# project_out: one ScalarE copy and one VectorE subtraction for the high/low split of left operands 0 and 1, through new strided SBUF views

A Trainium2 kernel in raw Bass, reviewed for correctness before it was run.

## The reference

~~~python
import math
import jax, jax.numpy as jnp
from jax import lax
import numpy as np
D_MODEL = 1024
BATCH = 1
SEQ = 4096
DEPTH = 2
N_MIXERS = 2
N_SSM_LAYERS = (DEPTH + 1) // 2
N_CONV_LAYERS = DEPTH // 2
SSM_WIDTH = D_MODEL
SSM_GROUP = 16
SSM_GROUPS = SSM_WIDTH // SSM_GROUP
SSM_STATE = 64
SSM_CHUNK = 128
DT_MIN = 0.001
DT_MAX = 0.1
CONV_WIDTH = D_MODEL
CONV_K = 3
N_GROUPS = 4
EXPERTS_PER_GROUP = 8
N_EXPERTS = N_GROUPS * EXPERTS_PER_GROUP
TOP_K = 2
D_EXPERT = D_MODEL // 2
RMS_EPS = 1e-6
kernel_name = 'hybrid_s5_shortconv_hier_moe'
def rmsnorm(x, g):
    x32 = x.astype(jnp.float32)
    y = x32 * lax.rsqrt(jnp.mean(x32 * x32, axis=-1, keepdims=True) + RMS_EPS)
    return (y * g.astype(jnp.float32)).astype(x.dtype)
def modulate(h, shift, scale):
    return h * (1 + scale[:, None, :]) + shift[:, None, :]
def _complex_affine_combine(e1, e2):
    a1r, a1i, b1r, b1i = e1
    a2r, a2i, b2r, b2i = e2
    return (a2r * a1r - a2i * a1i,
            a2r * a1i + a2i * a1r,
            a2r * b1r - a2i * b1i + b2r,
            a2r * b1i + a2i * b1r + b2i)
def s5_mixer(h, w_in, lam_re, lam_im, log_dt, b_re, b_im, c_re, c_im, d_skip, w_glu):
    f32 = jnp.float32
    bsz, seq, _ = h.shape
    u = (h @ w_in).astype(f32)
    lr, li = lam_re.astype(f32), lam_im.astype(f32)
    dt = jnp.exp(log_dt.astype(f32))[:, None]
    mag = jnp.exp(lr * dt)
    ab_re = mag * jnp.cos(li * dt)
    ab_im = mag * jnp.sin(li * dt)
    den = lr * lr + li * li
    cf_re = ((ab_re - 1) * lr + ab_im * li) / den
    cf_im = (ab_im * lr - (ab_re - 1) * li) / den
    br, bi = b_re.astype(f32), b_im.astype(f32)
    bb_re = cf_re[..., None] * br - cf_im[..., None] * bi
    bb_im = cf_re[..., None] * bi + cf_im[..., None] * br
    cr, ci = c_re.astype(f32), c_im.astype(f32)
    n_chunks = seq // SSM_CHUNK
    uc = u.reshape(bsz, n_chunks, SSM_CHUNK, SSM_GROUPS, SSM_GROUP).transpose(1, 0, 2, 3, 4)
    blk_shape = (bsz, SSM_CHUNK, SSM_GROUPS, SSM_STATE)
    a_re = jnp.broadcast_to(ab_re, blk_shape)
    a_im = jnp.broadcast_to(ab_im, blk_shape)
    def chunk_step(carry, u_blk):
        h_re, h_im = carry
        bu_re = jnp.einsum('btgk,gpk->btgp', u_blk, bb_re)
        bu_im = jnp.einsum('btgk,gpk->btgp', u_blk, bb_im)
        A_re, A_im, S_re, S_im = lax.associative_scan(
            _complex_affine_combine, (a_re, a_im, bu_re, bu_im), axis=1)
        st_re = S_re + A_re * h_re[:, None] - A_im * h_im[:, None]
        st_im = S_im + A_re * h_im[:, None] + A_im * h_re[:, None]
        y = (jnp.einsum('btgp,gkp->btgk', st_re, cr)
             - jnp.einsum('btgp,gkp->btgk', st_im, ci))
        return (st_re[:, -1], st_im[:, -1]), y
    h0 = jnp.zeros((bsz, SSM_GROUPS, SSM_STATE), f32)
    _, ys = lax.scan(chunk_step, (h0, h0), uc)
    y = ys.transpose(1, 0, 2, 3, 4).reshape(bsz, seq, SSM_WIDTH) + d_skip.astype(f32) * u
    y = jax.nn.gelu(y).astype(h.dtype)
    val, gate = jnp.split(y @ w_glu, 2, axis=-1)
    return val * jax.nn.sigmoid(gate)
def short_conv_mixer(h, w_in, conv_w, w_out):
    b_g, c_g, v = jnp.split(h @ w_in, 3, axis=-1)
    u = c_g * v
    z = lax.conv_general_dilated(
        u, conv_w[:, None, :].astype(u.dtype), window_strides=(1,),
        padding=[(CONV_K - 1, 0)], dimension_numbers=('NWC', 'WIO', 'NWC'),
        feature_group_count=CONV_WIDTH)
    return (b_g * z) @ w_out
def hier_moe(h, wg, bg, we, be, w1, w3, w2):
    f32 = jnp.float32
    bsz, seq, d = h.shape
    T = bsz * seq
    hf = h.reshape(T, d)
    g_prob = jax.nn.softmax((hf @ wg).astype(f32) + bg.astype(f32), axis=-1)
    gp, gi = lax.top_k(g_prob, 1)
    e_logits = ((hf @ we).astype(f32) + be.astype(f32)).reshape(T, N_GROUPS, EXPERTS_PER_GROUP)
    e_sel = jnp.take_along_axis(e_logits, gi[:, :, None], axis=1)[:, 0]
    ev, ei = lax.top_k(e_sel, TOP_K)
    wts = gp * jax.nn.softmax(ev, axis=-1)
    eid = gi * EXPERTS_PER_GROUP + ei
    flat_e = eid.reshape(-1)
    order = jnp.argsort(flat_e)
    tok = order // TOP_K
    sizes = jnp.bincount(flat_e, length=N_EXPERTS).astype(jnp.int32)
    xs = hf[tok]
    a = lax.ragged_dot(xs, w1, sizes)
    b = lax.ragged_dot(xs, w3, sizes)
    o = lax.ragged_dot(jax.nn.silu(a) * b, w2, sizes)
    o = o * wts.reshape(-1)[order][:, None].astype(o.dtype)
    y = jnp.zeros_like(hf).at[tok].add(o)
    return y.reshape(bsz, seq, d)
def setup_inputs(seed: int = 0) -> dict:
    f32 = jnp.float32
    key = jax.random.key(seed)
    ks = jax.random.split(key, 32)
    def nrm(k, shape, scale):
        return jax.random.normal(k, shape, f32) * scale
    n_idx = jnp.arange(SSM_STATE, dtype=f32)
    ssm_shape = (N_SSM_LAYERS, SSM_GROUPS, SSM_STATE)
    return {
        'x': nrm(ks[0], (BATCH, SEQ, D_MODEL), 1.0),
        'c': nrm(ks[1], (BATCH, D_MODEL), 1.0),
        'ada_w': nrm(ks[2], (DEPTH, D_MODEL, 6 * D_MODEL), 0.1 * D_MODEL ** -0.5),
        'ada_b': nrm(ks[3], (DEPTH, 6 * D_MODEL), 0.02),
        'norm1_g': 1.0 + nrm(ks[4], (DEPTH, D_MODEL), 0.02),
        'norm2_g': 1.0 + nrm(ks[5], (DEPTH, D_MODEL), 0.02),
        'ssm_w_in': nrm(ks[6], (N_SSM_LAYERS, D_MODEL, SSM_WIDTH), D_MODEL ** -0.5),
        'ssm_lam_re': -0.5 + nrm(ks[7], ssm_shape, 0.01),
        'ssm_lam_im': math.pi * n_idx + nrm(ks[8], ssm_shape, 0.01),
        'ssm_log_dt': jax.random.uniform(ks[9], (N_SSM_LAYERS, SSM_GROUPS), f32,
                                         math.log(DT_MIN), math.log(DT_MAX)),
        'ssm_b_re': nrm(ks[10], (N_SSM_LAYERS, SSM_GROUPS, SSM_STATE, SSM_GROUP), (2 * SSM_GROUP) ** -0.5),
        'ssm_b_im': nrm(ks[11], (N_SSM_LAYERS, SSM_GROUPS, SSM_STATE, SSM_GROUP), (2 * SSM_GROUP) ** -0.5),
        'ssm_c_re': nrm(ks[12], (N_SSM_LAYERS, SSM_GROUPS, SSM_GROUP, SSM_STATE), SSM_STATE ** -0.5),
        'ssm_c_im': nrm(ks[13], (N_SSM_LAYERS, SSM_GROUPS, SSM_GROUP, SSM_STATE), SSM_STATE ** -0.5),
        'ssm_d': nrm(ks[14], (N_SSM_LAYERS, SSM_WIDTH), 1.0),
        'ssm_w_glu': nrm(ks[15], (N_SSM_LAYERS, SSM_WIDTH, 2 * D_MODEL), SSM_WIDTH ** -0.5),
        'conv_w_in': nrm(ks[16], (N_CONV_LAYERS, D_MODEL, 3 * CONV_WIDTH), D_MODEL ** -0.5),
        'conv_w': nrm(ks[17], (N_CONV_LAYERS, CONV_K, CONV_WIDTH), CONV_K ** -0.5),
        'conv_w_out': nrm(ks[18], (N_CONV_LAYERS, CONV_WIDTH, D_MODEL), CONV_WIDTH ** -0.5),
        'moe_wg': nrm(ks[19], (DEPTH, D_MODEL, N_GROUPS), D_MODEL ** -0.5),
        'moe_bg': nrm(ks[20], (DEPTH, N_GROUPS), 0.01),
        'moe_we': nrm(ks[21], (DEPTH, D_MODEL, N_EXPERTS), D_MODEL ** -0.5),
        'moe_be': nrm(ks[22], (DEPTH, N_EXPERTS), 0.01),
        'moe_w1': nrm(ks[23], (DEPTH, N_EXPERTS, D_MODEL, D_EXPERT), D_MODEL ** -0.5),
        'moe_w3': nrm(ks[24], (DEPTH, N_EXPERTS, D_MODEL, D_EXPERT), D_MODEL ** -0.5),
        'moe_w2': nrm(ks[25], (DEPTH, N_EXPERTS, D_EXPERT, D_MODEL), D_EXPERT ** -0.5),
        'final_g': 1.0 + nrm(ks[26], (D_MODEL,), 0.02),
    }
def reference(x, c, ada_w, ada_b, norm1_g, norm2_g,
              ssm_w_in, ssm_lam_re, ssm_lam_im, ssm_log_dt, ssm_b_re, ssm_b_im,
              ssm_c_re, ssm_c_im, ssm_d, ssm_w_glu,
              conv_w_in, conv_w, conv_w_out,
              moe_wg, moe_bg, moe_we, moe_be, moe_w1, moe_w3, moe_w2, final_g):
    cond = jax.nn.silu(c)
    for i in range(DEPTH):
        mod = cond @ ada_w[i] + ada_b[i]
        sh1, sc1, g1, sh2, sc2, g2 = jnp.split(mod, 6, axis=-1)
        hn = modulate(rmsnorm(x, norm1_g[i]), sh1, sc1)
        j = i // N_MIXERS
        if i % N_MIXERS == 0:
            out = s5_mixer(hn, ssm_w_in[j], ssm_lam_re[j], ssm_lam_im[j], ssm_log_dt[j],
                           ssm_b_re[j], ssm_b_im[j], ssm_c_re[j], ssm_c_im[j],
                           ssm_d[j], ssm_w_glu[j])
        else:
            out = short_conv_mixer(hn, conv_w_in[j], conv_w[j], conv_w_out[j])
        x = x + (1 + g1)[:, None, :] * out
        hn = modulate(rmsnorm(x, norm2_g[i]), sh2, sc2)
        x = x + (1 + g2)[:, None, :] * hier_moe(hn, moe_wg[i], moe_bg[i], moe_we[i], moe_be[i],
                                                moe_w1[i], moe_w3[i], moe_w2[i])
    return rmsnorm(x, final_g)
_drawn_inputs = setup_inputs
def setup_inputs(seed=0):
    import zlib
    import numpy as np
    out = dict(_drawn_inputs(seed))
    spreads = {}
    factors = {}
    for name, (base, spread) in spreads.items():
        noise = np.random.default_rng([zlib.crc32(name.encode()), seed]).standard_normal(out[name].shape)
        drawn = base * np.exp(spread * noise) if base else spread * noise
        out[name] = __import__('jax').numpy.asarray(drawn.astype(out[name].dtype))
    for name, factor in factors.items():
        out[name] = (out[name] * factor).astype(out[name].dtype)
    return out
~~~

## The kernel before

This version passed the check below.

Parts that the change does not touch are left out, as marked.

~~~python
from contextlib import ExitStack
import numpy as np
import concourse.bass as bass
from concourse import mybir
F32 = mybir.dt.float32
F32R = mybir.dt.float32r
I32 = mybir.dt.int32
ALU = mybir.AluOpType
ACT = mybir.ActivationFunctionType
AX = mybir.AxisListType
P = 128
D = 1024
KD = D // P
T = 4096
NT = T // P
HALF = 512
L = T // P
G, S, CH = 64, 64, 16
KB = L * CH // P
SB = L // KB
BG = 4
NB = G // BG
NG, EG, NE = 4, 8, 32
KH = KD // 2
SUPER = T // (2 * HALF)
CHUNKS = 4
SEVEN = 7
FE = 512
KF = FE // P
TILES = 2 * T // P + NE
SLOTS = (TILES + 1) * P
EPS = 1e-6
LINE = 512
MOD = 6 * D
# ... lines 35 to 52 left out
class Core:
    def __init__(self, nc, ctx):
        self.nc, self.ctx = nc, ctx
    def sem(self, name, n=None):
        if n is None:
            return self.nc.alloc_semaphore(name)
        return [self.nc.alloc_semaphore(f"{name}{i}") for i in range(n)]
# ... lines 60 to 62 left out
    def line_up(self, ctx, name, shape):
        if 4 * int(np.prod(shape[1:])) >= 2048:
            gap = -(-(-self.nc.sbuf_base // 32) * 32) % LINE
            if gap:
                ctx.enter_context(self.nc.sbuf_tensor(name + "_gap", [P, gap // 4], F32))
    def sb(self, ctx, name, shape, dt=F32):
        self.line_up(ctx, name, shape)
        return ctx.enter_context(self.nc.sbuf_tensor(name, shape, dt))
# ... lines 71 to 81 left out
    def ps(self, ctx, name, shape):
        return ctx.enter_context(self.nc.psum_tensor(name, shape, F32))
# ... lines 84 to 108 left out
class PartialSums:
    SLOTS = 3
# ... lines 111 to 175 left out
def ssm_front(core, ident, x, norm_g, w_in, lam_re, lam_im, log_dt, b_re, b_im, c_re, c_im, d_skip, tab, u_stage, u_halves, u_dram, rot_dram, cond,
              c_in, ada_w, ada_b, partial):
    nc = core.nc
    TWO_PI = 2 * np.pi
    C1 = 6.28125
    C2 = float(np.float32(TWO_PI - C1))
    BLK, QUARTERS, LANES = 4, 4, 32
    FINE, COARSE = 8, L * 4 // 8
# ... lines 184 to 186 left out
    SUMS_FROM, SUMS_OVER, LAST = 9, 21, NT // BLK - 1
# ... lines 188 to 204 left out
    with ExitStack() as ctx:
# ... lines 206 to 227 left out
        X, Y = (nc.alloc_sbuf_tensor_at(f"t_b{n}", [P, G, CH], F32, offset=o) for n, o in zip("xy", h_lo_at))
# ... lines 229 to 240 left out
        T_LOADS = 16 * 5
# ... lines 242 to 244 left out
        ROT_FIRST = 4
# ... lines 246 to 357 left out
        def _(dve):
# ... lines 359 to 437 left out
            def norm(i, s):
# ... lines 439 to 441 left out
                shifted(s)
            def low(i, s):
                dve.wait_ge(thi[s], 2 * i + 2)
                dve.tensor_tensor(h_lo[s][:], pT[s][:], h_hi[s][:].bitcast(F32), ALU.subtract) \
# ... lines 446 to 630 left out
def ssm_scan(core, ident, tab, u_stage, u_halves, u_dram, rot_dram, y_dram, k_dram, partial, mod_dram):
    nc = core.nc
    LANES, PAD = 32, (SB - 1) * CH
# ... lines 634 to 648 left out
    FIRST, SUMS = 2 * D, (MOD - 2 * D) // P
    start, diag_set = core.sem("s_dve_start"), core.sem("s_diag_set")
    with ExitStack() as ctx:
# ... lines 652 to 659 left out
        O = [core.sbs(ctx, f"s_o{b}_", BG, [P, L + 1, CH]) for b in range(2)]
        R = [core.sbs(ctx, f"s_r{b}_", BG, [P, L, CH]) for b in range(2)]
# ... lines 662 to 677 left out
        def _(sp):
            def load(i, s):
                for g in range(BG):
                    n = number(i, s, g)
                    sp.wait_ge(ut_psum, n + 1)
                    sp.dma_start(flat(us[g][:]), u_dram[bass.ds(n, 1)].squeeze(0)).then_inc(u_ld[g], 16)
            def load_rot(i, s):
                b = 2 * i + s
# ... lines 686 to 688 left out
            def toeplitz(i, s):
# ... lines 690 to 693 left out
                for g in range(BG):
                    moved = bass.AP(tensor=k_dram.tensor, offset=(s * P + g * LANES) * (PAD + L * CH),
                                    ap=[[CH, SB], [PAD + L * CH, CH], [1, L * CH]])
                    sp.dma_start(flat(R[s][g][:]), moved).then_inc(r_ld[s], 16)
            sp.dma_start(part[:].rearrange("p (q n) -> p q n", n=HALF), partial[0:SUMS * P // HALF].rearrange("q p n -> p q n")) \
              .then_inc(sum_ld, 16)
# ... lines 700 to 753 left out
        def _(dve):
# ... lines 755 to 804 left out
            def wound(i, s):
# ... lines 806 to 812 left out
                dve.tensor_tensor(sx[s][:, :, 1:], sx[s][:, :, 1:], gs_[:, :, 0:P - 1], ALU.subtract).then_inc(before, 1)
            def prepare(i, s, first, more):
                ii, ss = at(i, s, 1)
                table_o(i, s, (0, 1))
# ... lines 817 to 839 left out
        def _(act):
# ... lines 841 to 895 left out
            END = NB // 2 - 1
# ... lines 897 to 1017 left out
NL = NG + NE
RECORD = 2 + NG
class Routes:
    B = 4
    BATCHES = [(t, 4) for t in range(0, NT - 4, 4)] + [(NT - 4, 2), (NT - 2, 2)]
    SHIFTED = [(0, 3)] + [(t, 4) for t in range(3, NT - 1, 4)] + [(NT - 1, 1)]
# ... lines 1024 to 1034 left out
def project(core, ident, tag, layer, src, w, x_view, norm_g, wg, bg, we, be, mod_dram, x1_dram, hn_dram, routes, slots_dram,
# ... lines 1036 to 1038 left out
    NB_ = 4
# ... lines 1040 to 1047 left out
    BT = routes.B
    r_set, r_step, r_mask, r_psum, r_out = (sem(f"route_{n}") for n in ("set", "step", "mask", "in_psum", "read"))
    r_rec, r_st = sem("route_records"), sem("route_records_stored", 2)
    CLEARS, LAST = NE * T // (64 * P), len(routes.BATCHES) - 1
    records_of = lambda b: 16 * sum(len(routes.columns(c)) for c in range(b % 2, b + 1, 2))
    pad_st = sem("pad_stored")
    with ExitStack() as ctx:
# ... lines 1055 to 1076 left out
        OH = [room.take(f"oh{k}", [P, BT, NE]) for k in range(2)]
# ... lines 1078 to 1085 left out
        KQ = NB_
# ... lines 1087 to 1174 left out
        def _(dve):
            base = 2
            def low(i, s):
                dve.wait_ge(thi[s], 2 * i + 2)
                dve.tensor_tensor(h_lo[s][:], pT[:], h_hi[s][:].bitcast(F32), ALU.subtract).then_inc(tlo[s], 1)
# ... lines 1180 to 1263 left out
            chosen(dve.tensor_scalar(routes.base[:], io32[:], float(T), None, ALU.mult))
            low(0, 0)
            for q in range(KD):
                dve.wait_ge(w_hi_ready, q + 1)
# ... lines 1268 to 1273 left out
            def body(i, first, last):
                for s in range(2):
                    if not (last and s == 1):
                        low(*at(i, s, 1))
                    if not first:
                        out_logits(*at(i, s, -2))
# ... lines 1280 to 1425 left out
def project_out(core, ident, tag, layer, src, wt, x_view, norm_g, wg, bg, we, be, mod_dram, x1_dram, hn_dram, routes, slots_dram,
                ahead, ahead_at, z_last):
    nc = core.nc
    sem = lambda name, n=None: core.sem(f"{tag}_{name}", n)
    seven = Seven()
    PAIRS, BANKS = NT // 2, 4
    const_ld, w_ld, w_hi_ready, w_lo_ready = sem("const_loaded"), sem("w_loaded"), sem("w_hi"), sem("w_lo")
    odd_ld, even_ld = sem("odd_loaded", 2), sem("even_loaded")
    sums, left_hi, left_lo, prod, kept_out, read, step = (sem(n) for n in ("sums", "left_hi", "left_lo", "product", "kept", "banks_read", "dve_step"))
    xo_ld, xe_ld, xo_ready, xe_ready = sem("x_odd_loaded", 2), sem("x_even_loaded"), sem("x1_odd"), sem("x1_even")
    xo_st, xe_st, ho_st, he_st = sem("x1_odd_stored", 2), sem("x1_even_stored"), sem("hn_odd_stored"), sem("hn_even_stored")
# ... lines 1437 to 1439 left out
    BT = routes.B
    r_set, r_step, r_mask, r_psum, r_out = (sem(f"route_{n}") for n in ("set", "step", "mask", "in_psum", "read"))
    r_rec, r_st = sem("route_records"), sem("route_records_stored", 2)
    LAST = len(routes.SHIFTED) - 1
    records_of = lambda b: 16 * sum(len(routes.shifted_columns(c)) for c in range(b % 2, b + 1, 2))
    ODD_ROW, EVEN_ROW = (0, 1, 2, 3, 6), (4, 5)
    with ExitStack() as ctx:
        sb = lambda name, shape, dt=F32: core.sb(ctx, f"{tag}_{name}", shape, dt)
        sbs = lambda name, n, shape, dt=F32: core.sbs(ctx, f"{tag}_{name}", n, shape, dt)
        _, here = core.sb_at(ctx, f"{tag}_ahead", [P, ahead.size, 256])
        assert here == ahead_at
        w_raw, w_lo, w_hi = ahead.w_raw, ahead.w_lo, ahead.w_hi
        raw, hi, lo = ahead.left_raw, ahead.left_hi, ahead.left_lo
        odd, even = (ahead.src_odd, ahead.src_odd2), ahead.src_even
        sum1, sum2, kept, u2 = ahead.sum1, ahead.sum2, ahead.kept, ahead.u2
        u3 = sb("u3", [P, HALF])
        gain, shift = sb("gain", [P, D]), sb("shift", [P, D])
# ... lines 1457 to 1468 left out
        OH = [room.take(f"oh{k}", [P, BT, NE]) for k in range(2)]
# ... lines 1470 to 1488 left out
        def source(p, r):
            if r in (0, 1):
                return odd[p % 2][:, KH * r:KH * r + KH, :]
            if r == 4:
                return even[:, KH:, :]
# ... lines 1494 to 1497 left out
        def _(sp):
            def odd_rows(p):
                sp.dma_start(odd[p % 2][:], src_view[2 * p + 1]).then_inc(odd_ld[p % 2], 16)
            def even_rows(p):
                sp.wait_ge(left_lo, 7 * (p - 1) + 4 - 1)
                sp.dma_start(even[:], src_view[2 * p]).then_inc(even_ld, 16)
            def x_odd(p):
# ... lines 1505 to 1567 left out
        def _(dve):
            tt = dve.tensor_tensor
            c = Chain(dve, step)
            flat = lambda a: a.rearrange("p k f -> p (k f)")
            def out_logits(n):
                dve.wait_ge(lg_psum, n + 1)
# ... lines 1574 to 1623 left out
                dve.wait_ge(r_psum, b + 1)
                c(tt(tmp[:, 0:m, :], ranks_in(b).rearrange("p (t e) -> p t e", e=NE), routes.base[:].unsqueeze(1).broadcast_to([P, m, NE]), ALU.add))
                dve.sem_inc(r_out, 1)
                for k in range(2):
                    c(tt(OH[k][:, 0:m, :], OH[k][:, 0:m, :], tmp[:, 0:m, :], ALU.mult))
                    c(red(routes.place_f[:, k * BT:k * BT + m].unsqueeze(2), OH[k][:, 0:m, :], AX.X, ALU.add))
                c(dve.tensor_copy(routes.place[b % 2][:], routes.place_f[:]))
                dve.sem_inc(r_rec, 1)
            def left_sums(p, which):
                o, e = odd[p % 2], even
                if which == 1:
                    dve.wait_ge(even_ld, 16 * p)
                    dve.wait_ge(left_lo, 7 * (p - 1) + 5 - 1)
                    tt(sum1[:], flat(e[:, 0:KH, :]), flat(e[:, KH:, :]), ALU.add).then_inc(sums, 1)
                elif which == 2:
                    dve.wait_ge(odd_ld[p % 2], 16 * (p // 2) + (16 if p % 2 else 0))
                    dve.wait_ge(sums, 4 * p + 1)
                    tt(sum2[:], sum1[:], flat(o[:, 0:KH, :]), ALU.subtract).then_inc(sums, 1)
                elif which == 3:
                    if p:
                        dve.wait_ge(prod, 7 * (p - 1) + 3 + 1)
                    tt(raw[3][:], o[:, 0:KH, :], e[:, 0:KH, :], ALU.subtract).then_inc(sums, 1)
                else:
                    if p:
                        dve.wait_ge(prod, 7 * (p - 1) + 6 + 1)
                    dve.wait_ge(sums, 4 * p + 2)
                    tt(flat(raw[6][:]), flat(o[:, KH:, :]), sum2[:], ALU.subtract).then_inc(sums, 1)
            def low(p, r):
                dve.wait_ge(left_hi, 7 * p + r - 1)
                tt(lo[r][:], source(p, r), hi[r][:].bitcast(F32), ALU.subtract).then_inc(left_lo, 1)
            def w_low(r):
                if r > 3:
                    dve.wait_ge(w_hi_ready, r - 3)
                tt(w_lo[r][:], w_raw[r][:], w_hi[r][:].bitcast(F32), ALU.subtract).then_inc(w_lo_ready, 1)
            def from_bank(p, r, out, other):
                m = 7 * p + r
                dve.wait_ge(prod, m + 1)
                return tt(out, bank[m % BANKS], other, ALU.add).then_inc(read, 1)
            def normed(p, s):
                n, x = 2 * p + s, xo[p % 2] if s else xe
                dve.wait_ge(std, n + 1)
                dve.reciprocal(stat[s][:, 2:3], stat[s][:, 1:2]).then_inc(recips, 1)
                dve.wait_ge(recips, n + 1)
                c(dve.scalar_tensor_tensor(out=hn[s][:], in0=x[:], scalar=stat[s][:, 2:3], in1=gain[:], op0=ALU.mult, op1=ALU.mult))
                tt(hn[s][:], hn[s][:], shift[:], ALU.add).then_inc(hn_ready, 1)
            A, B = slice(0, HALF), slice(HALF, D)
            def slot(p, s):
                q, more, x = p + 1, p + 1 < PAIRS, xo[p % 2]
                if s == 0:
                    if p:
                        left_sums(p, 4)
                        odd_done(p - 1)
                        normed(p - 1, 0)
                        low(p, 6)
                elif s == 1:
                    dve.wait_ge(kept_out, p + 1)
                    dve.wait_ge(xo_ld[p % 2], 16 * (p // 2) + 16)
                    c(tt(x[:, A], x[:, A], kept[:], ALU.add))
                    if more:
                        low(q, 0)
                    if p:
                        normed(p - 1, 1)
                    if chosen_at(p) is not None:
                        choose(chosen_at(p))
                elif s == 2:
                    from_bank(p, 1, x[:, A], x[:, A])
                    if more:
                        low(q, 1)
                        left_sums(q, 1)
                        left_sums(q, 2)
                    if p >= 2:
                        out_logits(2 * (p - 2) + 1)
                elif s == 3:
                    from_bank(p, 2, u2[:], kept[:])
                    if more:
                        low(q, 2)
                    if placed_at(p) is not None:
                        settle(placed_at(p))
                elif s == 4:
                    dve.wait_ge(read, 7 * p + 2)
                    from_bank(p, 3, u3[:], u2[:])
                    dve.wait_ge(read, 7 * p + 3)
                    dve.wait_ge(xe_ld, 16 * p + 16)
                    both = xe[:].rearrange("p (a b) -> p a b", a=2)
                    c(tt(both, both, u3[:].unsqueeze(1).broadcast_to([P, 2, HALF]), ALU.add))
                    if more:
                        left_sums(q, 3)
                elif s == 5:
                    from_bank(p, 4, xe[:, A], xe[:, A])
                    if more:
                        low(q, 3)
                        low(q, 4)
                else:
                    from_bank(p, 5, xe[:, B], xe[:, B])
                    dve.wait_ge(read, 7 * p + 5)
# ... lines 1719 to 1722 left out
                    if p:
                        out_logits(2 * (p - 1))
                    if placed_at(p) is not None and more:
                        place(placed_at(p))
                    if more:
                        low(q, 5)
            def odd_done(p):
                x = xo[p % 2]
# ... lines 1731 to 1733 left out
            dve.sem_inc(sums, 2)
            dve.sem_inc(left_lo, 1)
            dve.memset(eps[:], EPS).then_inc(eps_set, 1)
            left_sums(0, 3)
            w_low(3)
            low(0, 3)
            low(0, 4)
            left_sums(0, 4)
            w_low(4)
            low(0, 5)
            low(0, 6)
            slot(0, 1)
            w_low(5)
# ... lines 1747 to 1750 left out
            dve.wait_ge(r_set, 5)
            chosen(dve.tensor_copy(io32[:], io_i[:]))
            chosen(dve.tensor_copy(routes.token[:], tok_i[:]))
            chosen(dve.tensor_scalar(routes.base[:], io32[:], float(T), None, ALU.mult))
            slot(0, 4)
            slot(0, 5)
            dve.wait_ge(const_ld, 7 * 16)
            fold_scale(dve, c, gain[:], hn[0][:])
            slot(0, 6)
            for p in range(1, PAIRS):
                for s in range(SEVEN):
                    slot(p, s)
            odd_done(PAIRS - 1)
            normed(PAIRS - 1, 0)
            normed(PAIRS - 1, 1)
            out_logits(NT - 3)
            place(LAST - 2)
            out_logits(NT - 2)
            choose(LAST - 1)
            settle(LAST - 1)
            place(LAST - 1)
            out_logits(NT - 1)
            choose(LAST)
            settle(LAST)
            place(LAST)
        @block.scalar
        def _(act):
            def high(p, r):
                if r in (0, 1):
                    act.wait_ge(odd_ld[p % 2], 16 * (p // 2) + (16 if p % 2 else 0))
                elif r == 4:
                    act.wait_ge(even_ld, 16 * p)
                else:
                    act.wait_ge(sums, 4 * p + {5: 1, 2: 2, 3: 3, 6: 4}[r])
                if p:
                    act.wait_ge(prod, 7 * (p - 1) + r + 1)
                act.activation(hi[r][:], source(p, r), ACT.Copy).then_inc(left_hi, 1)
            def w_high(r):
                if r == 5:
                    act.wait_ge(w_ld, 16)
                act.activation(w_hi[r][:], w_raw[r][:], ACT.Copy).then_inc(w_hi_ready, 1)
            def square(p, s):
                n, x = 2 * p + s, xo[p % 2] if s else xe
                act.wait_ge(xo_ready if s else xe_ready, p + 1)
                if p:
                    act.wait_ge(ho_st if s else he_st, 16 * p)
                    act.wait_ge(ht_psum, n - 1)
                act.activation(hn[s][:], x[:], ACT.Square, accum_out=stat[s][:, 0:1]).then_inc(squares, 1)
                act.wait_ge(squares, n + 1)
                act.activation(stat[s][:, 1:2], stat[s][:, 0:1], ACT.Sqrt, scale=1.0 / D, bias=eps[:, 0:1]).then_inc(std, 1)
            def keep(p):
                m = 7 * p
                act.wait_ge(prod, m + 1)
                if p:
                    act.wait_ge(read, 7 * (p - 1) + 2)
                act.activation(kept[:], bank[m % BANKS], ACT.Copy).then_inc(kept_out, 1)
            def out_h(n):
                act.wait_ge(ht_psum, n + 1)
                act.activation(hT_of(n)[:], pH_of(n), ACT.Copy).then_inc(ht_out, 1)
            def out_lT(n):
                act.wait_ge(lt_psum, n + 1)
                act.activation(lT_of(n)[0:64 + NL, :], pH_of(n)[0:64 + NL, 1, :], ACT.Copy).then_inc(lt_out, 1)
            def slot(p, s):
                q, more = p + 1, p + 1 < PAIRS
                if s == 0 and p:
                    if p >= 2:
                        out_h(2 * (p - 2) + 1)
                    high(p, 6)
                    square(p - 1, 1)
                if s == 1:
                    keep(p)
                    if p >= 2:
                        out_lT(2 * (p - 2) + 1)
                if s == 4 and p:
                    out_h(2 * (p - 1))
                if s == 5 and p:
                    out_lT(2 * (p - 1))
                for r in {1: (0,), 2: (1,), 3: (2,), 5: (3, 4), 6: (5,)}.get(s, ()) if more else ():
                    high(q, r)
                if s == 6:
                    square(p, 0)
            act.sem_inc(left_hi, 1)
            act.wait_ge(eps_set, 1)
            high(0, 3)
            high(0, 4)
            w_high(4)
            high(0, 5)
            high(0, 6)
            slot(0, 1)
            w_high(5)
            w_high(6)
            for s in range(2, SEVEN):
                slot(0, s)
            for p in range(1, PAIRS):
                for s in range(SEVEN):
                    slot(p, s)
            square(PAIRS - 1, 1)
            for n in range(NT - 3, NT):
                out_h(n)
                out_lT(n)
        @block.tensor
        def _(pe):
            def free(m):
                p, r = m // SEVEN, m % SEVEN
                if r == 0:
# ... lines 1856 to 1858 left out
            def op(p, r):
                m = 7 * p + r
                if m >= 2:
                    pe.wait_ge(left_lo, m - 1)
                if p == 0 and r >= 3:
                    pe.wait_ge(w_lo_ready, r - 2)
                if m >= BANKS:
                    free(m - BANKS)
                for k in range(KH):
                    last = product(pe, bank[m % BANKS], (hi[r][:, k, :], lo[r][:, k, :]), (w_hi[r][:, k, :], w_lo[r][:, k, :]),
                                   k == 0, k == KH - 1)
                last.then_inc(prod, 1)
            def turned_hn(n):
                pe.wait_ge(hn_ready, n + 1)
# ... lines 1873 to 1928 left out
def moe(core, ident, tag, layer, routes, slots_dram, table, w1, w3, w2, mod_dram, hn_dram, x1_dram, partial=None, next_w=None,
# ... lines 1930 to 1933 left out
    ZS, LASTS = TILES + 3, (routes.shifted_columns if layer else routes.columns)(-1)
    LAST = (len(routes.BATCHES) - 1) % 2
# ... lines 1936 to 1953 left out
    FB, LATE = 12, 2
# ... lines 1955 to 1960 left out
    with ExitStack() as ctx:
# ... lines 1962 to 2009 left out
        of = lambda view, e: view[bass.ds(e, 1)].squeeze(0)
        flat = lambda a: a.rearrange("p a b -> p (a b)")
        paged = slots_dram.rearrange("(a p) r -> a (p r)", p=P)
        def first_tile(eng, e, least=0):
# ... lines 2014 to 2017 left out
        def _(sp):
# ... lines 2019 to 2027 left out
            load_w13(0, 0, 1)
            sp.dma_start(flat(gate2[:]), row(mod_dram[layer:layer + 1, :], G2 * D, D)).then_inc(gate_ld, 16)
            load_w2(0, 0)
            load_w2(0, 1)
            sp.wait_ge(slots_ready, 2)
            load_w13(1, 1, 0)
            load_w13(1, 1, 1)
            def ahead(i, s, w13):
                e = 2 * i + s
                for n in range(2):
# ... lines 2038 to 2045 left out
            with sp.Fori(0, NE // 2 - 1) as i:
                for s in range(2):
                    ahead(i, s, True)
            ahead(NE // 2 - 1, 0, False)
            if next_w is not None:
                sp.wait_ge(b_mm, 2 * first_tile(sp, NE - 1, 1))
# ... lines 2052 to 2063 left out
        def _(pool):
# ... lines 2065 to 2093 left out
            def scatter(t):
# ... lines 2095 to 2097 left out
                pool.sem_inc(scat, 1)
                pool.indirect_dma_start(x1_dram, bass.IndirectOffsetOnAxis(ap=sx[:, 0:1], axis=0), flat(ob[:]), None,
                                        compute_op=ALU.add).then_inc(sc_st, 16)
                pool.wait_ge(sc_st, 16 * t + 16)
# ... lines 2102 to 2332 left out
        def _(dve):
# ... lines 2334 to 2416 left out
            def out(t, n):
# ... lines 2418 to 2420 left out
                tile_ = nc.s_assert_within(t, 0, TILES - 1, skip_runtime_bounds_check_because="no choice of experts "
                                           "fills more than TILES tiles")
                dve.scalar_tensor_tensor(out=ob[:, n, :], in0=pO[:, n, :], scalar=wslot[:, bass.ds(tile_, 1)],
                                         in1=gate2[:, n, :], op0=ALU.mult, op1=ALU.mult).then_inc(o_out, 1)
# ... lines 2425 to 2464 left out
            def late_out(t, i):
# ... lines 2466 to 2470 left out
                for n in range(2):
                    dve.wait_ge(o_psum, 2 * t + n + 3)
                    tile_ = nc.s_assert_within(t, 0, TILES - 1, skip_runtime_bounds_check_because="no choice of experts "
                                               "fills more than TILES tiles")
                    dve.scalar_tensor_tensor(out=ob[:, n, :], in0=pO[:, n, :], scalar=wslot[:, bass.ds(tile_, 1)],
                                             in1=gate2[:, n, :], op0=ALU.mult, op1=ALU.mult).then_inc(o_out, 1)
# ... lines 2477 to 2529 left out
PLAIN, MIXED = 0, 1
class Seven:
    B11, B12, B21, B22, T2, T1, T4, T3 = range(8)
    XS = (B11, B21, T2, T3, T4, T1, B22)
    WS = ((PLAIN, 0, 0), (PLAIN, 1, 0), (MIXED, 0, 0), (MIXED, 0, 1), (PLAIN, 1, 1), (MIXED, 1, 1), (MIXED, 1, 0))
    READ = {1: 0, 2: 3, 3: 6, 4: 9, 5: 12, 6: 18}
    COPIES, READS = 3, 21
    def __init__(self):
        self.ops = (CHUNKS - 1) * SUPER * SEVEN
        self.steps = []
        self.by_block = []
        mixes = [(MIXED, 1, kk) for kk in range(KH)]
        sums = [(PLAIN, sb, kk) for sb in range(SUPER) for kk in range(KH)]
        for b in range(2 * SUPER):
            first = len(self.steps)
            for _ in range(4 if b == 2 * SUPER - 1 else 2 if b else 0):
                self.steps.append(sums.pop(0))
            for _ in range(2 if b == 0 else 1 if b < 3 else 0):
                self.steps.append(mixes.pop(0))
            self.by_block.append(range(first, len(self.steps)))
        assert not sums and not mixes
        self.turns = [(kk, q) for q in range(4) for kk in range(KH)]
        self.small = [(c, kk, j) for c in range(2, CHUNKS) for kk in range(KH) for j in range(3)]
    def chunk(self, n):
        return 1 + n // (SUPER * SEVEN)
    def sb(self, n):
        return n % (SUPER * SEVEN) // SEVEN
    def index_of(self, kind, which):
        return [i for i, st in enumerate(self.steps) if st[0:2] == (kind, which)]
class Ahead:
    def __init__(self, nc, at_byte):
        kb = lambda name, k, shape, dt=F32: nc.alloc_sbuf_tensor_at(f"ahead_{name}", shape, dt, offset=at_byte + 1024 * k)
        both = lambda name, k, shape, n: (kb(f"{name}_raw{n}", k, shape), kb(f"{name}_lo{n}", k, shape, F32R),
                                          kb(f"{name}_hi{n}", k + 4 * int(np.prod(shape[1:])) // 1024, shape, F32R))
        self.w_raw, self.w_lo, self.w_hi = zip(*(both("w", 48 + 16 * r, [P, KH, HALF], r) for r in range(SEVEN)))
        self.left_raw, self.left_lo, self.left_hi = zip(*(both("left", k, [P, KH, P], r) for r, k in enumerate((16, 20, 0, 28, 40, 32, 36))))
        self.src_odd, self.src_even, self.src_odd2 = (kb(f"src{n}", k, [P, KD, P]) for n, k in enumerate((12, 4, 24)))
        self.sum1, self.sum2, self.kept, self.u2 = (kb(f"sum{n}", k, [P, HALF]) for n, k in enumerate((8, 10, 44, 46)))
        self.size = 160
def conv_in(core, ident, tag, x_dram, norm_g, mod_row, w_in, conv_w, xr_dram, ws_dram, z_dram, w_next, gate_row, wt_dram, ahead, next_at, first_w, z_last):
    nc = core.nc
    NC_, MC = CHUNKS, 2
    W = P * MC
    TB, TPB = T // HALF, HALF // P
    GROUPS = 3 * MC
    RING, TILES_ = 4, 3
    KBYTES = 1024
    seven = Seven()
    OPS, COPIES, READS = seven.ops, seven.COPIES, seven.READS
    JS = (1, 2, 0)
    NEXT_W = {OPS - 5: 0, OPS - 3: 1, OPS - 2: 2, OPS - 1: 3}
    BY_VECTOR, EARLY_W = 3, (0, 1, 2, 3, 4, 6)
    sem = lambda name, n=None: core.sem(f"{tag}_{name}", n)
    cw_ld = sem("taps_loaded")
    mod_ld, gain_ready, eps_set, squares, std = sem("mod_loaded"), sem("gain"), sem("eps_set"), sem("squares"), sem("std")
    n_ld, n_step, n_ready = sem("rows_loaded", 2 * TPB), sem("norm_step"), sem("norm_ready")
    t_psum, t_out, r_hi, r_lo = sem("xT_in_psum"), sem("xT_read"), sem("xT_hi"), sem("xT_lo")
    raw_st = sem("raw_stored", RING)
    mm, c_out, used, step = sem("bank"), sem("c_out"), sem("banks_read"), sem("dve_step")
    mix_ld, mix_step, mix_st = sem("mix_loaded", TILES_), sem("mix_step"), sem("mix_stored", TILES_)
    small_ld, small_st = sem("small_mix_loaded", 2), sem("small_mix_stored", 2)
    w_ld, w_high_, w_low_ = sem("w_loaded", SEVEN), sem("w_hi"), sem("w_lo")
    x_ld, x_high_, x_low_ = sem("x_loaded", RING), sem("x_hi"), sem("x_lo")
    prod, copied, read, chain_ = (sem(n) for n in ("product", "copied", "sums_read", "chain"))
    turn_ld, turn_step, turn_st, gate_ld = sem("next_mix_loaded"), sem("next_mix_step"), sem("next_mix_stored", 2), sem("next_gate_loaded")
    n_w_ld, n_w_hi, n_w_lo = sem("next_w_loaded", SEVEN), sem("next_w_hi"), sem("next_w_lo")
# ... lines 2596 to 2598 left out
    with ExitStack() as ctx:
        sb = lambda name, shape, dt=F32: core.sb(ctx, f"{tag}_{name}", shape, dt)
        sbs = lambda name, n, shape, dt=F32: core.sbs(ctx, f"{tag}_{name}", n, shape, dt)
        at_ = lambda name, kb, shape, dt=F32: nc.alloc_sbuf_tensor_at(f"{tag}_{name}", shape, dt, offset=next_at + kb * KBYTES)
        core.line_up(ctx, f"{tag}_room", [P, D])
        assert -(-nc.sbuf_base // 32) * 32 == next_at
# ... lines 2605 to 2653 left out
        def _(sp):
# ... lines 2655 to 2672 left out
            def next_weights(r):
                sp.dma_start(ahead.w_raw[r][:], wt_dram[seven.XS[r]].rearrange("k p f -> p k f")).then_inc(n_w_ld[r], 16)
            for j in range(2 * TPB):
                sp.dma_start(rows[j][:], x_view[j]).then_inc(n_ld[j], 16)
# ... lines 2677 to 2701 left out
            for n in range(OPS):
                more = n + RING < OPS
                again = seven.sb(n) == SUPER - 1 and seven.chunk(n) + 1 < NC_
                if more or again or n in range(OPS - 6, OPS - 1):
                    sp.wait_ge(prod, 3 * n + 3)
                if more:
                    operand(n + RING)
                if again:
# ... lines 2710 to 2715 left out
                if n == OPS - 5:
                    for q in range(2):
                        sp.wait_ge(y_st[q], 16 * ((NC_ - 2) * SUPER + 1))
                    sp.dma_start(ahead.src_odd[:], src_view[1]).then_inc(src_ld[0], 16)
                if n == OPS - 4:
                    sp.dma_start(ahead.src_even[:], src_view[0]).then_inc(src_ld[1], 16)
                    next_weights(2)
                if n == OPS - 3:
# ... lines 2724 to 2730 left out
        def _(act):
# ... lines 2732 to 2760 left out
            def keep(n, i):
                group = n // SEVEN
                act.wait_ge(prod, 3 * n + i + 1)
                if group:
                    act.wait_ge(read, READS * (group - 1) + seven.READ[2] + i + 1)
# ... lines 2766 to 2795 left out
            for n in range(OPS):
# ... lines 2797 to 2808 left out
                if n in NEXT_W:
                    act.wait_ge(prod, 3 * n)
                    act.wait_ge(n_w_ld[NEXT_W[n]], 16)
                    act.activation(ahead.w_hi[NEXT_W[n]][:], ahead.w_raw[NEXT_W[n]][:], ACT.Copy).then_inc(n_w_hi, 1)
                if n == OPS - 4:
                    act.wait_ge(src_ld[0], 16)
                    for h in range(2):
                        act.activation(ahead.left_hi[h][:], ahead.src_odd[:, KH * h:KH * h + KH, :], ACT.Copy).then_inc(src_high, 1)
                if n == OPS - 1:
                    act.wait_ge(src_sum, 2)
                    act.activation(ahead.left_hi[2][:], ahead.sum2[:].rearrange("p (k f) -> p k f", f=P), ACT.Copy).then_inc(src_high, 1)
            group = OPS // SEVEN - 1
            for q, (m, t) in ((2, (1, 1)), (3, (0, 1))):
# ... lines 2822 to 2825 left out
        def _(pe):
# ... lines 2827 to 2880 left out
            for n in range(OPS):
# ... lines 2882 to 2885 left out
                for i, j in enumerate(JS):
# ... lines 2887 to 2890 left out
                    for kk in range(KH):
                        last = product(pe, bank(n, j)[:], (w_hi[r][:, kk, j, :], w_lo[r][:, kk, j, :]),
                                       (op_hi[s][:, kk, :], op_lo[s][:, kk, :]), kk == 0, kk == KH - 1)
                    last.then_inc(prod, 1)
        @block.gpsimd
        def _(pool):
# ... lines 2897 to 3006 left out
            TURNS = {6: (0, 1, 1, 1), 7: (0, 1, 1, 1), 8: (0, 1, 1, 1), 9: (1, 1, 1, 1), 10: (1, 1, 1, 0)}
# ... lines 3008 to 3022 left out
        def _(dve):
# ... lines 3024 to 3077 left out
            for b in range(TB):
                q = lambda m: Chain(dve, step, base_of(0) + 1 + (b * MC + m) * per)
                more = b + 1 < TB
                for k in range(2 if more else 0):
                    x_low(b + 1, k)
                taps_of(b, b % 2, 0, q(0))
                for k in range(2, 4 if more else 2):
                    x_low(b + 1, k)
                gated(b, 0)
                for k in range(4, KD if more else 4):
                    x_low(b + 1, k)
                if not more:
                    for r in range(2):
                        w_low(1, r)
# ... lines 3092 to 3101 left out
            def summed(n, i, q, out):
                r, group = n % SEVEN, n // SEVEN
                dve.wait_ge(prod, 3 * n + i + 1)
                if r in (1, 2):
                    dve.wait_ge(copied, COPIES * group + i + 1)
# ... lines 3107 to 3120 left out
            def next_low(r):
                dve.wait_ge(n_w_hi, r + 1)
                dve.tensor_tensor(ahead.w_lo[r][:], ahead.w_raw[r][:], ahead.w_hi[r][:].bitcast(F32), ALU.subtract).then_inc(n_w_lo, 1)
            for n in range(OPS):
                r, group = n % SEVEN, n // SEVEN
# ... lines 3126 to 3158 left out
                if n == OPS - 3:
                    flat = lambda a: a.rearrange("p k f -> p (k f)")
                    dve.wait_ge(src_ld[1], 16)
                    dve.tensor_tensor(ahead.sum1[:], flat(ahead.src_even[:, 0:KH, :]), flat(ahead.src_even[:, KH:, :]), ALU.add).then_inc(src_sum, 1)
                    dve.wait_ge(src_sum, 1)
                    dve.tensor_tensor(ahead.sum2[:], ahead.sum1[:], flat(ahead.src_odd[:, 0:KH, :]), ALU.subtract).then_inc(src_sum, 1)
                if n == OPS - 2:
                    dve.wait_ge(src_high, 3)
                    dve.tensor_tensor(ahead.left_lo[2][:], ahead.sum2[:].rearrange("p (k f) -> p k f", f=P), ahead.left_hi[2][:].bitcast(F32),
                                      ALU.subtract).then_inc(src_low, 1)
                if n == OPS - 4:
# ... lines 3170 to 3175 left out
def program(nc, x, c, ada_w, ada_b, norm1_g, norm2_g, ssm_w_in, ssm_lam_re, ssm_lam_im, ssm_log_dt, ssm_b_re,
            ssm_b_im, ssm_c_re, ssm_c_im, ssm_d, ssm_w_glu, conv_w_in, conv_w, conv_w_out, moe_wg, moe_bg, moe_we,
            moe_be, moe_w1, moe_w3, moe_w2, final_g, out):
    dram = lambda name, shape, dt=F32: nc.dram_tensor(name, shape, dt).ap()
# ... lines 3180 to 3217 left out
_INS = ["x", "c", "ada_w", "ada_b", "norm1_g", "norm2_g", "ssm_w_in", "ssm_lam_re", "ssm_lam_im", "ssm_log_dt",
        "ssm_b_re", "ssm_b_im", "ssm_c_re", "ssm_c_im", "ssm_d", "ssm_w_glu", "conv_w_in", "conv_w", "conv_w_out",
        "moe_wg", "moe_bg", "moe_we", "moe_be", "moe_w1", "moe_w3", "moe_w2", "final_g"]
_OUTS = [((1, T, D), "float32")]
def kernel(**inputs):
# ... lines 3223 to 3228 left out
    for name in _INS:
        a = _np.ascontiguousarray(inputs[name])
        arrays[f"in_{name}_dram"] = a
        args.append(nc.dram_tensor(f"in_{name}_dram", a.shape, _mybir.dt.from_np(a.dtype), kind="ExternalInput").ap())
    for i, (shape, dtype) in enumerate(_OUTS):
        dt = _mybir.dt.from_np(_np.dtype(dtype))
        args.append(nc.dram_tensor(f"out_{i}_dram", shape, dt, kind="ExternalOutput").ap())
# ... lines 3236 to 3239 left out
~~~

## The change

Operands 0 and 1 of each Strassen-like step are the two halves of the same odd row tile, so splitting them into float32r high and low parts took two ScalarE copies and two VectorE subtractions per pair of tiles. The change adds `plain_hi` and `plain_lo`, views that step 4 KiB and so cover the high (or low) buffers of both operands. It then does each split in a single instruction in slot 2. Each merged instruction raises its semaphore by two, so all later counts stay as they were.

~~~diff
--- before.py
+++ after.py
@@ -1647,8 +1647,12 @@
                     if p:
                         dve.wait_ge(prod, 7 * (p - 1) + 6 + 1)
                     dve.wait_ge(sums, 4 * p + 2)
                     tt(flat(raw[6][:]), flat(o[:, KH:, :]), sum2[:], ALU.subtract).then_inc(sums, 1)
+            def low_plain(p):
+                dve.wait_ge(left_hi, 7 * p)
+                tt(ahead.plain_lo[:, :, 0:HALF], flat(odd[p % 2]).rearrange("p (a f) -> p a f", f=HALF), ahead.plain_hi[:, :, 0:HALF].bitcast(F32),
+                   ALU.subtract).then_inc(left_lo, 2)
             def low(p, r):
                 dve.wait_ge(left_hi, 7 * p + r - 1)
                 tt(lo[r][:], source(p, r), hi[r][:].bitcast(F32), ALU.subtract).then_inc(left_lo, 1)
             def w_low(r):
@@ -1678,18 +1682,16 @@
                 elif s == 1:
                     dve.wait_ge(kept_out, p + 1)
                     dve.wait_ge(xo_ld[p % 2], 16 * (p // 2) + 16)
                     c(tt(x[:, A], x[:, A], kept[:], ALU.add))
-                    if more:
-                        low(q, 0)
                     if p:
                         normed(p - 1, 1)
                     if chosen_at(p) is not None:
                         choose(chosen_at(p))
                 elif s == 2:
                     from_bank(p, 1, x[:, A], x[:, A])
                     if more:
-                        low(q, 1)
+                        low_plain(q)
                         left_sums(q, 1)
                         left_sums(q, 2)
                     if p >= 2:
                         out_logits(2 * (p - 2) + 1)
@@ -1774,8 +1776,13 @@
             settle(LAST)
             place(LAST)
         @block.scalar
         def _(act):
+            def high_plain(p):
+                act.wait_ge(odd_ld[p % 2], 16 * (p // 2) + (16 if p % 2 else 0))
+                act.wait_ge(prod, 7 * (p - 1) + 2)
+                act.activation(ahead.plain_hi[:, :, 0:HALF], odd[p % 2].rearrange("p k f -> p (k f)").rearrange("p (a f) -> p a f", f=HALF), ACT.Copy) \
+                    .then_inc(left_hi, 2)
             def high(p, r):
                 if r in (0, 1):
                     act.wait_ge(odd_ld[p % 2], 16 * (p // 2) + (16 if p % 2 else 0))
                 elif r == 4:
@@ -1824,9 +1831,11 @@
                 if s == 4 and p:
                     out_h(2 * (p - 1))
                 if s == 5 and p:
                     out_lT(2 * (p - 1))
-                for r in {1: (0,), 2: (1,), 3: (2,), 5: (3, 4), 6: (5,)}.get(s, ()) if more else ():
+                if s == 2 and more:
+                    high_plain(q)
+                for r in {3: (2,), 5: (3, 4), 6: (5,)}.get(s, ()) if more else ():
                     high(q, r)
                 if s == 6:
                     square(p, 0)
             act.sem_inc(left_hi, 1)
@@ -2562,8 +2571,9 @@
         both = lambda name, k, shape, n: (kb(f"{name}_raw{n}", k, shape), kb(f"{name}_lo{n}", k, shape, F32R),
                                           kb(f"{name}_hi{n}", k + 4 * int(np.prod(shape[1:])) // 1024, shape, F32R))
         self.w_raw, self.w_lo, self.w_hi = zip(*(both("w", 48 + 16 * r, [P, KH, HALF], r) for r in range(SEVEN)))
         self.left_raw, self.left_lo, self.left_hi = zip(*(both("left", k, [P, KH, P], r) for r, k in enumerate((16, 20, 0, 28, 40, 32, 36))))
+        self.plain_hi, self.plain_lo = kb("plain_hi", 18, [P, 2, 2 * HALF], F32R), kb("plain_lo", 16, [P, 2, 2 * HALF], F32R)
         self.src_odd, self.src_even, self.src_odd2 = (kb(f"src{n}", k, [P, KD, P]) for n, k in enumerate((12, 4, 24)))
         self.sum1, self.sum2, self.kept, self.u2 = (kb(f"sum{n}", k, [P, HALF]) for n, k in enumerate((8, 10, 44, 46)))
         self.size = 160
 def conv_in(core, ident, tag, x_dram, norm_g, mod_row, w_in, conv_w, xr_dram, ws_dram, z_dram, w_next, gate_row, wt_dram, ahead, next_at, first_w, z_last):
~~~

## The check

The check is the build for the chip, then a run in the instruction-level simulator with its race detector on. The run must end, and the outputs must be finite and agree with the reference within bounds. The ways it can end:

A. it passes
B. a data race: two accesses to the same memory (SBUF, PSUM or DRAM) that nothing orders, a PSUM bank conflict among them
C. a semaphore race: a wait that different increments can meet, or an increment or clear that is not ordered with a wait and can change what the wait sees
D. deadlock or hang: instructions wait on each other for ever, whether the build finds the cycle, the simulator stops, or the run times out
E. NaN or inf turns up in an output or on the way
F. wrong values: finite, but they differ from the reference by more than the check allows
G. a read of memory that was never written or still holds another tile's data, or an access out of bounds
H. the build refuses the kernel: no space, an operand or instruction that the hardware rules do not allow, or a check of the builder such as low-precision accumulation
I. the chip stops the program with an error

## The review, before the run

**Addresses.** A left buffer is `[P, KH, P]`, 4·4·128 = 2 KiB per partition.
- Operand 0 has `lo` at KiB 16–18 and `hi` at 18–20. Operand 1 has `lo` at 20–22 and `hi` at 22–24.
- `plain_hi` starts at 18 with rows of 2·HALF·4 = 4 KiB, so `[:, :, 0:HALF]` touches 18–20 and 22–24. `plain_lo` at 16 touches 16–18 and 20–22. All four ranges match.
- The `plain_hi` handle runs nominally to 26, over the first half of `src_odd2` (24–28). The slice never goes past 24, so an access-level detector sees no overlap.

**Layout.** `odd` is `[P, KD, P]`. Flattened and split at 512, part 0 is k = 0..3 and part 1 is k = 4..7. These are the slices that `source(p, 0)` and `source(p, 1)` return. PE still reads `hi[r][:, k, :]`, which names the same bytes in the same order. Both new views are F32R, and the copy and subtraction are unchanged in kind, so the numerics hold.

**`left_hi`.** It starts at 1, and the four copies for p = 0 bring it to 5.
- Before pair q the count is 7q−2. `high_plain` lifts it to 7q, and `low_plain` waits for exactly `7 * p` with p = q.
- `high(q, 2)` then gives 7q+1, which is what `low(q, 2)` awaits.

**`left_lo`.** It has the same sequence on VectorE.
- PE's `op(q, 0)` waits 7q−1 and `op(q, 1)` waits 7q. Both are met by the one increment from 7q−2 to 7q, which fires after both halves are written.
- `even_rows` and `left_sums(q, 1)` wait for counts of later operands in a pair, which are unchanged.
- Each semaphore is raised by one engine only, in order, so no other increment can meet a wait.

**Reuse in flight.** PE reads operands 0 and 1 of pair p−1 until prod reaches 7(p−1)+1 and 7(p−1)+2. `high_plain` waits `7 * (p - 1) + 2`, so both products are finished before ScalarE overwrites either `hi`. VectorE inherits that order through `left_hi` before it overwrites either `lo`. `high_plain` is called only for q ≥ 1, so it needs no guard for p = 0.

**Source rows.** The `odd_ld` wait has the old formula: q = 1 needs 16, q = 2 needs 16 on the other semaphore, q = 3 needs 32. VectorE reads `odd` after ScalarE has waited for the load. `left_sums(q, 4)`, the last reader of `odd`, still follows `low_plain` in VectorE order. A reload gated on that sum therefore stays ordered. The gate is in omitted lines.

**Deadlock.** ScalarE in slot 2 waits for product (p, 1), exactly as the old `high(q, 1)` did. VectorE loses a wait in slot 1 and meets the same one in slot 2. PE needs `left_lo` for (q, 0) only after `op(p, 6)`. In the prologue `w_high(5)` no longer follows a copy of pair 1, and `op(0, 1)` needs no `left_lo`. No new cycle appears.

**First trip.** Pair 0 still takes operands 0 to 2 from `conv_in`, through the old handles to the same bytes.

**Least trust.** Two builder questions remain.
- `flat(odd[p % 2])` and `odd[p % 2].rearrange(...)` call `rearrange` on the allocated tensor without `[:]`, while other visible SBUF calls slice first. Tensors are described as offering `rearrange`, so this probably builds.
- `.then_inc(left_hi, 2)` puts an increment of two on a compute instruction. The Trainium skill's front page gives one as the compute increment. The visible code has only `dve.sem_inc(sums, 2)` as a separate instruction. A plain added value should be accepted.

`bitcast(F32)` on the strided slice keeps the element size and a contiguous last dimension, so it should pass. The operands have one partition and two free dimensions, which is no concern.

A 0.79, B 0.03, C 0.03, D 0.03, E 0.01, F 0.02, G 0.01, H 0.07, I 0.01

Forecast: A

## The result

The version read memory that it had not written, or went out of bounds.

~~~text
RuntimeError: Attempt to read data for sbuf tensor ahead_left_hi0_72 (id: 42) accessed memory that's potentially conflicting with
  - ahead_plain_hi_91 (line 2570, 
~~~

## The repair

A later version passed the same check. Against the failing version:

~~~diff
--- before.py
+++ after.py
@@ -2567,18 +2567,20 @@
         return [i for i, st in enumerate(self.steps) if st[0:2] == (kind, which)]
 class Ahead:
     def __init__(self, nc, at_byte):
         kb = lambda name, k, shape, dt=F32: nc.alloc_sbuf_tensor_at(f"ahead_{name}", shape, dt, offset=at_byte + 1024 * k)
         both = lambda name, k, shape, n: (kb(f"{name}_raw{n}", k, shape), kb(f"{name}_lo{n}", k, shape, F32R),
                                           kb(f"{name}_hi{n}", k + 4 * int(np.prod(shape[1:])) // 1024, shape, F32R))
         self.w_raw, self.w_lo, self.w_hi = zip(*(both("w", 48 + 16 * r, [P, KH, HALF], r) for r in range(SEVEN)))
         self.left_raw, self.left_lo, self.left_hi = zip(*(both("left", k, [P, KH, P], r) for r, k in enumerate((16, 20, 0, 28, 40, 32, 36))))
         self.plain_hi, self.plain_lo = kb("plain_hi", 18, [P, 2, 2 * HALF], F32R), kb("plain_lo", 16, [P, 2, 2 * HALF], F32R)
+        views = lambda a: tuple(a[:, n, 0:HALF].rearrange("p (k f) -> p k f", f=P) for n in range(2))
+        self.left_hi, self.left_lo = views(self.plain_hi) + self.left_hi[2:], views(self.plain_lo) + self.left_lo[2:]
         self.src_odd, self.src_even, self.src_odd2 = (kb(f"src{n}", k, [P, KD, P]) for n, k in enumerate((12, 4, 24)))
         self.sum1, self.sum2, self.kept, self.u2 = (kb(f"sum{n}", k, [P, HALF]) for n, k in enumerate((8, 10, 44, 46)))
         self.size = 160
 def conv_in(core, ident, tag, x_dram, norm_g, mod_row, w_in, conv_w, xr_dram, ws_dram, z_dram, w_next, gate_row, wt_dram, ahead, next_at, first_w, z_last):
     nc = core.nc
     NC_, MC = CHUNKS, 2
     W = P * MC
     TB, TPB = T // HALF, HALF // P
     GROUPS = 3 * MC
~~~

## Why

**The lines.** `kb` allocates a separate SBUF tensor at a fixed byte offset on each call. The change adds two such tensors over existing ones: `self.plain_hi, self.plain_lo = kb("plain_hi", 18, ...), kb("plain_lo", 16, ...)`. The writes for operands 0 and 1 in `project_out` move to the new names, while the reader keeps the old ones. `op` still passes `hi[r][:, k, :]` and `lo[r][:, k, :]`, with `hi` and `lo` taken from `ahead.left_hi` and `ahead.left_lo`.

**The bytes.** `left_hi[0]` occupies KiB 18–20 of the region. `plain_hi[:, 0, 0:HALF]` starts at KiB 18 and is 512·4 = 2 KiB long, so it covers the same range. The data is where PE looks for it, but another tensor wrote it.

**The order of events.**
1. For pair 0, `conv_in` writes `ahead.left_hi[0]` and PE reads `hi[0]`. Writer and reader use one name.
2. `high_plain(1)` waits for product count 2, which means after `op(0, 1)`. It then writes `plain_hi` over the same bytes.
3. `low_plain(1)` reads `plain_hi` and writes `plain_lo`, raising `left_lo` from 5 to 7.
4. `op(1, 0)` has m = 7 and waits for `left_lo` 6. It then reads `hi[0]`, which is `ahead_left_hi0`, over bytes last written as `plain_hi`.

Step 4 fits the message: a read for `ahead_left_hi0_72` met memory conflicting with `ahead_plain_hi_91`. In `project_out`, the call `low(q, 0)` is gone, so `op` is the only visible reader of `hi[0]` after step 2. The message's line 2570 is the `kb` lambda, where the tensor is allocated. It does not locate the read.

**Why aliasing alone is not the fault.** The version before aliased too, and it passed. `both` puts `raw` and `lo` at the same offset `k`, for example `left_raw[3]` and `left_lo[3]` at KiB 28. There `raw[3]` is written as `raw[3]` and presumably read as `raw[3]` through `source(p, 3)`, whose branch is in omitted lines. It is then overwritten as `lo[3]` and read as `lo[3]`. What the change adds to the visible code is a read through a name other than the last writer's.

**The repair.** `views` cuts `a[:, n, 0:HALF]` into `[P, KH, P]`. The next line makes `left_hi[0]`, `left_hi[1]`, `left_lo[0]` and `left_lo[1]` views of `plain_hi` and `plain_lo`. Writes in `conv_in`, the merged writes and PE's reads now all go through one tensor for the high parts and one for the low parts. By the same reading both halves are needed, since `lo[0]` and `lo[1]` had the same mismatch with `plain_lo`; a version with only the `hi` half was not run.

No address, instruction order or semaphore count changes. The repair therefore satisfies the checker's ownership rule and corrects no data.

**What it clears.** `plain_hi` still spans 18–26 in name, over `plain_lo` and the first half of `src_odd2`, and the repaired version passes. The nominal extent was not the cause. The `then_inc(..., 2)` calls, the `rearrange` without `[:]`, the moved calls and the removed waits are unchanged and passed too.

**Not settled.** The message is cut short, so the instruction and trip come from the code. The checker's full rule is not shown.

## On a chip

Probably only the checker objects. The code puts both names on the same bytes, the `left_hi`, `left_lo` and `prod` waits order the accesses, and the repair changes no address or wait. The Trainium skill's page "SBUF — State Buffer" describes an operand as a start address with steps and counts, with no tensor name; no run on a chip is shown.

## The review in hindsight

The step that fell short is "PE still reads `hi[r][:, k, :]`, which names the same bytes in the same order." That is true of the bytes, but the review took equal bytes to make a legal read. The note on the first trip, "through the old handles to the same bytes", was right for pair 0, where writer and reader share a name; the mismatch starts with pair 1.

The ownership question was raised only for the tail of `plain_hi` over `src_odd2`, where "an access-level detector sees no overlap". The real overlap, all of `left_hi[0]`, was treated purely as address arithmetic, and G was given 0.01.

The code showed the risk. `kb` makes a new tensor per call, so `plain_hi` and `left_hi[0]` are different tensors. Listing the last writer's name beside the reader's gives `plain_hi` against `left_hi[0]` at `op(1, 0)`. The same list for `raw` and `lo`, which share an offset, shows no mismatch in the visible code; the branches of `source` for operands 3 and 6 are in omitted lines.

The address, count, reuse and deadlock work is consistent with the repair, which passes with all of it unchanged. The two builder doubts placed under least trust also proved harmless.

## What to carry to other kernels

When a change adds a second tensor over bytes that an existing tensor already covers, write down for each read the name that last wrote those bytes and the name that reads them. The simulator here refused the read when the names differed, although addresses and ordering agreed. Aliases that are rewritten under their own name before being read passed. To reach the same data in two shapes, allocate one tensor and cut the others from it as views, as the repair did.
